# A change to a kernel

A Trainium2 kernel in raw Bass. Each change is traced through the code before it is run; then its result is given, and at the end why.

## The inputs

From the reference program:

~~~python
D_MODEL = 1024
BATCH = 1
SEQ = 256
DEPTH = 4
CHUNK = 64
QBLOCK = 128
ROPE_THETA = 10000.0
EPS = 1e-6
N_MIXERS = 3
N_A = (DEPTH + 2) // 3
N_B = (DEPTH + 1) // 3
N_C = DEPTH // 3
A_WIDTH = D_MODEL
CONV_WIDTH = 3
B_HEADS = 16
B_HEAD_DIM = 64
B_WIDTH = B_HEADS * B_HEAD_DIM
IDX_HEADS = 8
IDX_DIM = 64
IDX_ROPE_DIM = 32
TOPK_MAX = 256
B_IN_COLS = 4 * B_WIDTH + IDX_HEADS * IDX_DIM + IDX_DIM + IDX_HEADS
C_HEADS = 16
C_Q_LORA = 384
C_KV_LORA = 256
C_NOPE = 64
C_ROPE = 32
C_V = 64
C_QK = C_NOPE + C_ROPE
C_WIDTH = C_HEADS * C_V
C_IN_COLS = C_Q_LORA + C_KV_LORA + C_ROPE + C_WIDTH
DEPTH_2 = 2
N_MIXERS_2 = 2
EXPAND = 2
D_INNER = EXPAND * D_MODEL
POOL_WINDOWS = (2, 4, 8, 16)
N_POOL_GROUPS = len(POOL_WINDOWS)
POOL_GROUP_DIM = D_INNER // N_POOL_GROUPS
SB_HEADS = 16
SB_QK_DIM = 64
SB_V_DIM = D_INNER // SB_HEADS
SB_QK_WIDTH = SB_HEADS * SB_QK_DIM
Q_BLOCK = 128
RMS_EPS = 1e-6
N_POOL_LAYERS = (DEPTH_2 + 1) // 2
N_SB_LAYERS = DEPTH_2 // 2
def setup_inputs(seed=0):
    out = dict(first_inputs(seed))
    for name, value in second_inputs(seed + 1).items():
        if name != "x":
            out[name + "_2"] = value
    return out
def setup_inputs(seed=0):
    import zlib
    import numpy as np
    out = dict(_drawn_inputs(seed))
    spreads = {}
    factors = {'b_norm': 2.781,
     'b_q_norm': 8.0,
     'b_k_norm': 8.0,
     'c_norm': 8.0,
     'c_q_lat_norm': 8.0,
     'c_kv_lat_norm': 8.0,
     'c_q_norm': 8.0,
     'c_k_norm': 8.0,
     'norm_g_2': 4.042,
     'pool_scale_2': 7.192,
     'norm_f_2': 2.712}
    for name, (base, spread) in spreads.items():
        noise = np.random.default_rng([zlib.crc32(name.encode()), seed]).standard_normal(out[name].shape)
        drawn = base * np.exp(spread * noise) if base else spread * noise
        out[name] = __import__('jax').numpy.asarray(drawn.astype(out[name].dtype))
    for name, factor in factors.items():
        out[name] = (out[name] * factor).astype(out[name].dtype)
    return out
~~~

## The kernel

This version passes the check below. Parts that the changes do not touch are left out, as marked.

~~~python
from contextlib import ExitStack
import numpy as np
import concourse.bass as bass
from concourse import mybir
F32 = mybir.dt.float32
F32R = mybir.dt.float32r
I32 = mybir.dt.int32
ACT = mybir.ActivationFunctionType
ALU = mybir.AluOpType
ds = bass.ds
P = 128
D = 1024
T = 256
NK = D // P
NT = T // P
SLOT = 4096
EPS = 1e-6
NEG = -1.0e30
HIDDEN = -1.0e38
TAKEN = -3.0e38
TOPK = 64
HEADS = 16
W384 = 384
MAGIC = 12582912.0
TWO_PI = (6.28125, 0.0019350051879882812, float(np.float32(2 * np.pi - 6.28125 - 0.0019350051879882812)))
PI_SAFE = 3.1415925
A0, B0, C0, A1, P0, S0, END = 0, 10, 22, 36, 46, 62, 78
G_A, G_CW, G_CB, G_B, G_C, G_N2, G_NF = 0, 16, 64, 80, 88, 96, 112
G_QL, G_KVL, G_BQ, G_BK, G_CQ, G_CK, G_PS = 120, 123, 125, 126, 127, 128, 129
G_CK1 = 145
G_COLS = 146
C_ID, C_ONE, C_TRI, C_RB, C_RI, C_SEL1, C_SEL2, C_INV = 0, 128, 256, 384, 512, 640, 671, 701
C_COLS = 703
# ... lines 34 to 38 left out
    for col, block, half, used in ((C_RB, 64, 32, 64), (C_RI, 64, 16, 32)):
# ... lines 40 to 57 left out
    head_sel = np.repeat(np.eye(HEADS), 64, 1).astype(np.float32)
    return c, chunk, stick, count.reshape(1, 4 * T), head_sel
class Chain:
    def __init__(self, eng, sem):
        self.eng, self.sem, self.n, self.reg, self.per = eng, sem, 0, None, 0
    def value(self):
        return self.n if self.reg is None else self.reg * self.per + self.n
    def link(self, ins):
        self.n += 1
        ins.then_inc(self.sem, 1)
        self.eng.wait_ge(self.sem, self.value())
    def enter(self, reg, first, per):
        self.reg, self.per, self.n, self.start = reg, per, self.n - first * per, self.n
    def leave(self, trips):
        used = self.n + 0
        self.reg, self.n = None, self.start + trips * self.per
        return used
def build(nc, a, out):
    ctx = ExitStack()
    with ctx:
        base = [16512]
        def at(name, shape, dt, offset):
            return nc.alloc_sbuf_tensor_at(name, shape, dt, offset=offset)
        def put(name, shape, dt=F32):
            n = int(np.prod(shape[1:])) * 4
            offset = base[0]
            base[0] = (offset + n + 31) // 32 * 32
            return at(name, shape, dt, offset)
# ... lines 86 to 90 left out
        xh, xl = put("xh", [P, NK, T], F32R), put("xl", [P, NK, T], F32R)
        yh_at = base[0]
        yh, yl = put("yh", [P, NK, T], F32R), put("yl", [P, NK, T], F32R)
        sqx = at("sqx", [P, NK, T], F32, xh_at)
        sqy = at("sqy", [P, NK, T], F32, yh_at)
        arena_at = base[0]
        arena = put("arena", [P, 48, T])
        tile_bytes = 4 * T
        y2h = at("y2h", [P, NK, T], F32R, arena_at)
        y2l = at("y2l", [P, NK, T], F32R, arena_at + 8 * tile_bytes)
        pad = [at(f"pad{i}", [P, 4, T + 16], F32, arena_at + (16 + 5 * i) * tile_bytes) for i in range(3)]
        ph = at("ph", [P, 4, T], F32R, arena_at + 31 * tile_bytes)
        pl = at("pl", [P, 4, T], F32R, arena_at + 35 * tile_bytes)
        upad = at("upad", [P, T + 2], F32, arena_at + 18 * tile_bytes)
        xrow = at("xrow", [P, NT, D], F32, arena_at)
        grow = at("grow", [P, 2, P], F32, arena_at + 22 * tile_bytes)
        vB = at("vB", [P, NT, 1024], F32, arena_at + 16 * tile_bytes)
        vC = at("vC", [P, NT, 1024], F32, arena_at + 32 * tile_bytes)
        vS = at("vS", [P, NT, 2048], F32, arena_at + 16 * tile_bytes)
        score = at("score", [P, W384], F32, arena_at + 37 * tile_bytes)
        relu = [at(f"relu{i}", [P, W384], F32, arena_at + 37 * tile_bytes + 4 * W384 * (i + 1)) for i in range(2)]
        head_sel = at("head_sel", [HEADS, 64 * HEADS], F32, arena_at + 42 * tile_bytes)
        yrow = at("yrow", [P, NT, D], F32, arena_at + 16 * tile_bytes)
        count = at("count", [P, 4 * T], F32, arena_at + 43 * tile_bytes)
        cst = put("cst", [P, C_COLS])
        ident, ones, tri = (cst[:, c:c + P] for c in (C_ID, C_ONE, C_TRI))
        rotB, rotI = cst[:, C_RB:C_RB + P], cst[:, C_RI:C_RI + P]
        G = put("G", [P, G_COLS])
        table = put("table", [P, 4, T])
        mask = put("mask", [P, W384])
# ... lines 121 to 127 left out
        work = put("work", [P, 6, W384])
        ytmp = put("ytmp", [P, T])
        ropeA = work[:, 0:2, 0:T]
        assert base[0] <= 229344, base[0]
        acc = ctx.enter_context(nc.psum_tensor("acc", [P, 4, 512], F32))
        aux = ctx.enter_context(nc.psum_tensor("aux", [P, 4, 512], F32))
        sems = {}
        def sem(name):
            if name not in sems:
                sems[name] = ctx.enter_context(nc.semaphore(name))
            return sems[name]
# ... lines 139 to 142 left out
        def acc_tile(s, n):
            return acc[:, 2 * s + n // 2, (n % 2) * T:(n % 2) * T + T]
        def logit_buf(h):
            return work[:, (0, 1, 4)[h % 3], :], stat[:, h % 3, :]
        def aux_tile(n):
            return aux[:, n // 2, (n % 2) * T:(n % 2) * T + T]
# ... lines 149 to 156 left out
            shapes[first] = shapes[first + 1] = (4, 1024)
        for first in (P0 + 12, S0 + 12):
            for u in range(first, first + 4):
                shapes[u] = (4, 1024)
        def unit_shape(u):
            return shapes.get(u, (8, 512))
        def half_cut(u):
            k, c = unit_shape(u)
            return (k + 1) // 2 * c, k * c
        FILL = [(0, 0, 8), (1, 0, 8)] + [(f, 4 * half, 4) for f in range(2, 6) for half in range(2)]
        FILLED = (1, 2, 4, 6, 8, 10)
        def free_slot(eng, u):
            eng.wait_ge(lo_ready, 2 * u - 2)
        @block.sync
        def _(sp):
            def load(u, pieces):
                if u >= 2:
                    free_slot(sp, u)
                for dst, src in pieces:
                    sp.dma_start(dst, src).then_inc(landed[u % 2], 16)
            def slot(u, k, c):
                return raw[u % 2][:, 0:k * c].rearrange("p (k c) -> p k c", k=k)
            def rows(w, k0, k, c0, c):
                return w.rearrange("(k p) c -> p k c", p=P)[:, k0:k0 + k, c0:c0 + c]
            def plain(u, w, k0, c0):
                k, c = unit_shape(u)
                if k % 4 == 0:
                    cuts = [(i * k // 4, k // 4, 0, c) for i in range(4)]
                else:
                    cuts = [(0, k, i * c // 4, c // 4) for i in range(4)]
                load(u, [(slot(u, k, c)[:, ka:ka + kn, ca:ca + cn], rows(w, k0 + ka, kn, c0 + ca, cn))
                         for ka, kn, ca, cn in cuts])
            def conv_layer(u0, j):
                src = a["a_w_in"][j].rearrange("(k p) (s c) -> s p k c", p=P, s=4)
                def step(b, f, guard):
                    dst = slot(b, 8, 512)
                    if guard is not None:
                        sp.wait_ge(lo_ready, guard)
                    for s in range(4):
                        sp.dma_start(dst[:, :, s * P:s * P + P], src[s][:, :, ds(f * P, P)])\
                            .then_inc(landed[b], 16)
                if u0 == 0:
                    for b in range(2):
                        step(b, b, None)
                else:
                    for b in range(2):
                        step(b, b, 2 * (u0 + b) - 2)
                with sp.Fori(1, 4) as i:
                    for b in range(2):
                        step(b, i * 2 + b, i * 4 + 2 * (u0 + b) - 2)
                for h in range(2):
                    plain(u0 + 8 + h, a["a_w_out"][j], 4 * h, 0)
            sp.dma_start(cst[:, :], a["constants"]).then_inc(sem("cst_in"), 16)
            for t in range(NT):
                sp.dma_start(xrow[:, t, :], a["x"][0, t * P:(t + 1) * P, :]).then_inc(sem("x_in"), 16)
# ... lines 212 to 242 left out
                plain(S0 + 12 + h, a["sb_w_out_2"][0], 4 * h, 0)
            for t in range(NT):
                sp.wait_ge(sem("row_ready"), 2 * t + 2)
                sp.dma_start(out[0, t * P:(t + 1) * P, :], yrow[:, t, :]).then_inc(sem("stored"), 16)
            sp.wait_ge(sem("stored"), 16 * NT)
        @block.scalar
        def _(act):
            me = Chain(act, sem("act_chain"))
            A = nc.scalar.activation
            act.dma_start(table[:, 3, :].bitcast(I32), a["positions"].broadcast_to([P, T]))\
                .then_inc(sem("pos_in"), 16)
            act.dma_start(mask[:, :], a["chunk_mask"]).then_inc(sem("mask_in"), 16)
            act.dma_start(head_sel[:, :], a["head_sel"]).then_inc(sem("sel_in"), 16)
            act.wait_ge(sem("grow_clear"), 1)
            n = 0
            for col, name, c in ((G_A, "a_norm", 16), (G_CW, "a_conv_w", 48), (G_CB, "a_conv_b", 16),
                                 (G_B, "b_norm", 8), (G_C, "c_norm", 8), (G_N2, "norm_g_2", 16),
                                 (G_NF, "norm_f_2", 8), (G_QL, "c_q_lat_norm", 3), (G_KVL, "c_kv_lat_norm", 2)):
                act.dma_start(grow[col:col + c, 0, :], a[name].rearrange("(n c) -> n c", c=P))\
                    .then_inc(sem("grow_in"), 16)
            for half in range(2):
                act.dma_start(grow[G_BQ:G_BQ + 1, 0, 64 * half:64 * half + 64], a["b_q_norm"])\
                    .then_inc(sem("grow_in"), 16)
                act.dma_start(grow[G_BK:G_BK + 1, 0, 64 * half:64 * half + 64], a["b_k_norm"])\
                    .then_inc(sem("grow_in"), 16)
            act.dma_start(grow[G_CQ:G_CQ + 1, 0, 0:96], a["c_q_norm"]).then_inc(sem("grow_in"), 16)
            act.dma_start(grow[0:1, 1, 0:96], a["c_k_norm"]).then_inc(sem("grow_in"), 16)
            act.dma_start(grow[17:18, 1, 0:64], a["c_k_norm"][:, 0:64]).then_inc(sem("grow_in"), 16)
            act.dma_start(grow[1:17, 1, :], a["pool_scale_2"].rearrange("(n c) -> n c", c=P))\
                .then_inc(sem("grow_in"), 16)
            def split_half(b, lo, hi):
                A(whi[b][:, lo:hi], raw[b][:, lo:hi], ACT.Copy).then_inc(hi_ready, 1)
            def split(u, part=(0, 1)):
                cut, end = half_cut(u)
                if 0 in part:
                    act.wait_ge(landed[u % 2], 64 * (u // 2 + 1))
                    if u >= 2:
                        act.wait_ge(unit_done, u - 1)
                    split_half(u % 2, 0, cut)
                if 1 in part:
                    split_half(u % 2, cut, end)
            def renorm(m, gain):
                if gain is not None:
                    for n in range(NK):
                        act.wait_ge(sem("x_ready"), 4 * m + n // 2 + 1)
                        A(xh[:, n, :], xT[:, n, :], ACT.Copy, scale=G[:, gain + n:gain + n + 1])\
                            .then_inc(sem("xh_ready"), 1)
                for n in range(2):
                    act.wait_ge(sem("x_ready"), 4 * m + 2 * n + 2)
                    A(arena[:, 4 * n:4 * n + 4, :], xT[:, 4 * n:4 * n + 4, :], ACT.Square)\
                        .then_inc(sem("sq_ready"), 1)
            def root(m):
                act.wait_ge(sem("ms_ready"), m + 1)
                A(rT[:, 2:4], rT[:, 0:2], ACT.Sqrt).then_inc(sem("sd_ready"), 1)
            def y_high(count, dst, src):
                act.wait_ge(sem("y_ready"), count)
                A(dst, src, ACT.Copy).then_inc(sem("yh_ready"), 1)
            y_count = [0]
            def conv_layer(u0, m):
                cgS, zr, sz, yA = (arena[:, n, :] for n in (10, 12, 14, 17))
                def step(b, i, j, u):
                    act.wait_ge(unit_done, u + 1)
                    A(cgS, acc_tile(b, 1), ACT.Copy).then_inc(sem("cg_ready"), 1)
                    act.wait_ge(landed[b], i * 64 + 64 * (u0 // 2 + 2))
                    split_half(b, 0, SLOT // 2)
                    act.wait_ge(sem("zr_ready"), ky + j + 1)
                    A(sz, zr, ACT.Silu).then_inc(sem("sz_ready"), 1)
                    split_half(b, SLOT // 2, SLOT)
                    act.wait_ge(sem("y_ready"), y0 + j + 1)
                    A(yh[:, ds(j, 1), :], yA, ACT.Copy).then_inc(sem("yh_ready"), 1)
                y0 = y_count[0]
                ky = 0 if m == 0 else 8
                for b in range(2):
                    step(b, 0, b, u0 + b)
                with act.Fori(1, 4) as i:
                    for b in range(2):
                        step(b, i, i * 2 + b, i * 2 + (u0 + b))
                y_count[0] += 8
                split(u0 + 10)
# ... lines 322 to 327 left out
                act.wait_ge(sem("angle_ready"), n + 1)
# ... lines 329 to 334 left out
            def squares(dst, src, count):
                act.wait_ge(sem("qk_raw"), count)
                A(dst, src, ACT.Square).then_inc(sem("qk_sq"), 1)
            def head_root(count, buf):
                act.wait_ge(sem("hms_ready"), count)
                A(buf, buf, ACT.Sqrt).then_inc(sem("hsd_ready"), 1)
# ... lines 341 to 355 left out
            def values(v, u, n, s):
                act.wait_ge(unit_done, u + 1)
                for t in range(NT):
                    A(v[:, t, 512 * n:512 * n + 512], acc[:, 2 * s + t, :], ACT.Copy,
                      scale=rT[:, 4 + t:5 + t]).then_inc(sem("v_ready"), 1)
# ... lines 361 to 365 left out
            def silu(t, n, count):
                act.wait_ge(sem("z_raw"), count)
                A(arena[:, t:t + n, :], arena[:, t:t + n, :], ACT.Silu).then_inc(sem("z_ready"), 1)
# ... lines 369 to 474 left out
            for i in range(HEADS + 3):
# ... lines 476 to 490 left out
                    A(work[:, 4 + h % 2, :], work[:, h % 2, :], ACT.Exp).then_inc(sem("a_ready"), 1)
                if i in FILLED:
                    if f % 2:
                        silu(32 + 4 * (f // 2 + 1), 4, 9 + f // 2 + 1)
                        nc.scalar.preload_act_table_set("natural_log_exp_and_others")
                    split(S0 + 8 + f)
                if i >= 3:
                    h = i - 3
                    y_count[0] += 1
                    y_high(y_count[0], (yh if h < 8 else xh)[:, h % 8, :], ytmp[:, :])
            split(S0 + 14)
            split(S0 + 15)
            renorm(6, None)
            root(6)
            act.wait_ge(sem("rt_ready"), 7)
            for t in range(NT):
                for c in range(2):
                    act.wait_ge(sem("out_psum"), 2 * t + c + 1)
                    A(yrow[:, t, 512 * c:512 * c + 512], acc[:, 2 * t + c, :], ACT.Copy,
                      scale=rT[:, 4 + t:5 + t]).then_inc(sem("row_ready"), 1)
        @block.vector
        def _(dve):
            me = Chain(dve, sem("dve_chain"))
            V = nc.vector
            TT, TS, STT = V.tensor_tensor, V.tensor_scalar, V.scalar_tensor_tensor
            def split_half(b, lo, hi):
                TT(wlo[b][:, lo:hi], raw[b][:, lo:hi], whi[b][:, lo:hi].bitcast(F32), ALU.subtract)\
                    .then_inc(lo_ready, 1)
            def split(u):
                cut, end = half_cut(u)
                dve.wait_ge(hi_ready, 2 * u + 1)
                split_half(u % 2, 0, cut)
                dve.wait_ge(hi_ready, 2 * u + 2)
                split_half(u % 2, cut, end)
            def renorm(m, gain):
                if m == 0:
                    dve.wait_ge(sem("x_psum"), 1)
                for c in range(4):
                    if m:
                        if c < 3:
                            dve.wait_ge(sem("out_bank"), 3 * (m - 1) + c + 1)
                        else:
                            dve.wait_ge(unit_done, (A0, B0, C0, A1, P0, S0, END)[m])
                    dst = xT[:, 2 * c:2 * c + 2, :]
                    src = aux[:, c, :].rearrange("p (n t) -> p n t", n=2)
                    if m == 0:
                        V.tensor_copy(dst, src).then_inc(sem("x_ready"), 1)
                    else:
                        TT(dst, src, dst, ALU.add).then_inc(sem("x_ready"), 1)
                    if gain is None:
                        continue
                    for n in (2 * c, 2 * c + 1):
                        dve.wait_ge(sem("x_ready"), 4 * m + c + 1)
                        dve.wait_ge(sem("xh_ready"), 8 * m + n + 1)
                        STT(xl[:, n, :], xT[:, n, :], G[:, gain + n:gain + n + 1], xh[:, n, :].bitcast(F32),
                            ALU.mult, ALU.subtract).then_inc(sem("xl_ready"), 1)
            def newton(x, ms, t):
                me.link(TT(t, x, x, ALU.mult))
                me.link(STT(t, t, -0.5, ms, ALU.mult, ALU.mult))
                return STT(x, t, 1.5, x, ALU.add, ALU.mult)
            def factor(m, square=False, spread=True):
                dve.wait_ge(sem("ssq_done"), m + 1)
                TS(rT[:, 0:2], aux[:, 0, 0:2], 1.0 / D, EPS, ALU.mult, ALU.add).then_inc(sem("ms_ready"), 1)
                dve.wait_ge(sem("ms_ready"), m + 1)
                dve.wait_ge(sem("sd_ready"), m + 1)
                me.link(V.reciprocal(rT[:, 4:6], rT[:, 2:4]))
                newton(rT[:, 4:6], rT[:, 0:2], rT[:, 6:8]).then_inc(sem("rt_ready"), 1)
                if not spread:
                    return
                dve.wait_ge(sem("r_psum"), m + 1)
                me.link(V.tensor_copy(r[:, :], aux[:, 1, 0:T]))
                if square:
                    TT(r2[:, :], r[:, :], r[:, :], ALU.mult).then_inc(sem("r2_ready"), 1)
            def two(ap):
                return ap.rearrange("p (n t) -> p n t", n=2)
            rb = r[:, :].rearrange("p (n t) -> p n t", n=1).broadcast_to([P, 2, T])
            def take(u, t, name, scale=None, s=None):
                dve.wait_ge(unit_done, u + 1)
                for c in range(2):
                    src, dst = two(acc[:, 2 * (u % 2 if s is None else s) + c, :]), arena[:, t + 2 * c:t + 2 * c + 2, :]
                    if scale is None:
                        ins = TT(dst, src, rb, ALU.mult)
                    else:
                        ins = STT(dst, src, scale, rb, ALU.mult, ALU.mult)
                ins.then_inc(sem(name), 1)
            dve.wait_ge(sem("g_psum"), 1)
            me.link(V.tensor_copy(G[:, :], acc[:, 0, 0:G_COLS]))
            renorm(0, G_A)
            split(0)
            split(1)
            factor(0, square=True)
            def conv_layer(u0, j2, k):
                cgS, u0t, zr, bgr, sz, c1, g, yA = (arena[:, n, :] for n in (10, 11, 12, 13, 14, 15, 16, 17))
                w0 = G_CW + 24 * j2
                def col(n, j):
                    return G[:, ds(j + n, 1)]
                def step(b, j, u):
                    dve.wait_ge(unit_done, u + 1)
                    TT(zr, acc_tile(b, 3), r[:, :], ALU.mult).then_inc(sem("zr_ready"), 1)
                    dve.wait_ge(sem("cg_ready"), j + (8 * k + 1))
                    TT(u0t, cgS, acc_tile(b, 2), ALU.mult).then_inc(sem("u0_ready"), 1)
                    TT(bgr, acc_tile(b, 0), r[:, :], ALU.mult).then_inc(sem("acc_free"), 1)
                    dve.wait_ge(hi_ready, u * 2 + 5)
                    split_half(b, 0, SLOT // 2)
                    dve.wait_ge(sem("u_ready"), j + (8 * k + 1))
                    me.link(TS(c1, upad[:, 2:T + 2], col(w0 + 16, j), col(G_CB + 8 * j2, j), ALU.mult, ALU.add))
                    me.link(STT(c1, upad[:, 1:T + 1], col(w0 + 8, j), c1, ALU.mult, ALU.add))
                    me.link(STT(c1, upad[:, 0:T], col(w0, j), c1, ALU.mult, ALU.add))
                    dve.wait_ge(hi_ready, u * 2 + 6)
                    split_half(b, SLOT // 2, SLOT)
                    dve.wait_ge(sem("gate_ready"), j + (8 * k + 1))
                    TT(yA, c1, g, ALU.mult).then_inc(sem("y_ready"), 1)
                for b in range(2):
                    step(b, b, u0 + b)
                with dve.Fori(1, 4) as i:
                    me.enter(i, 1, 6)
                    for b in range(2):
                        step(b, i * 2 + b, i * 2 + (u0 + b))
                me.leave(3)
            conv_layer(A0, 0, 0)
            split(A0 + 10)
            dve.wait_ge(sem("pos_in"), 16)
            me.link(V.tensor_copy(arena[:, 0, :], table[:, 3, :].bitcast(I32)))
            for n in range(2):
                ang = arena[:, 1, :]
                me.link(TS(ang, arena[:, 0, :], cst[:, C_INV + n:C_INV + n + 1], None, ALU.mult))
                for s, quarter in ((0, 0.25), (1, 0.0)):
                    k_, w_ = arena[:, 2, :], work[:, 2 * n + s, 0:T]
                    me.link(TS(k_, ang, float(1 / (2 * np.pi)), quarter, ALU.mult, ALU.add))
                    me.link(TS(k_, k_, MAGIC, None, ALU.add))
                    me.link(TS(k_, k_, MAGIC, None, ALU.subtract))
                    me.link(STT(w_, k_, -TWO_PI[0], ang, ALU.mult, ALU.add))
                    me.link(STT(w_, k_, -TWO_PI[1], w_, ALU.mult, ALU.add))
                    me.link(STT(w_, k_, -TWO_PI[2], w_, ALU.mult, ALU.add))
                    if quarter:
                        me.link(TS(w_, w_, float(np.pi / 2), None, ALU.add))
                    TS(w_, w_, -PI_SAFE, PI_SAFE, ALU.max, ALU.min).then_inc(sem("angle_ready"), 1)
            renorm(1, G_B)
            split(B0 + 1)
            factor(1)
            take(B0, 32, "idx_raw")
            split(B0 + 2)
            u = B0 + 1
            dve.wait_ge(unit_done, u + 1)
            TT(arena[:, 36, :], acc_tile(1, 0), r[:, :], ALU.mult).then_inc(sem("idx_raw"), 1)
            for t in range(NT):
# ... lines 637 to 640 left out
            def rope_sin(rows, sin, b):
                n = rope_n[0]
                dve.wait_ge(sem("rot_psum"), n + 1)
                if n >= 2:
                    dve.wait_ge(sem("rope_done"), n - 1)
                TT(work[rows, 2 + n % 2, 0:T], aux[rows, 3, 0:T], sin[rows], ALU.mult)\
                    .then_inc(sem("sin_ready"), 1)
                rope_n[0] += 1
            ALL = slice(0, P)
# ... lines 650 to 671 left out
            def head_mean(count, buf, src, width):
                dve.wait_ge(sem("ssq_heads"), count)
                TS(buf, src, 1.0 / width, EPS, ALU.mult, ALU.add).then_inc(sem("hms_ready"), 1)
            def head_factor(n, sd, ms, t, src, width):
                dve.wait_ge(sem("hsd_ready"), n)
                me.link(V.reciprocal(sd, sd))
                me.link(TS(ms, src, 1.0 / width, EPS, ALU.mult, ALU.add))
                newton(sd, ms, t).then_inc(sem("hr_ready"), 1)
            head_mean(1, work[0:16, 4, 0:T], aux[0:16, 0, 0:T], 64)
            take(B0 + 4, 8, "qk_raw")
            split(B0 + 6)
            head_factor(1, work[0:16, 4, 0:T], r2[0:16, :], ytmp[0:16, :], aux[0:16, 0, 0:T], 64)
            def top64(lo, hi):
                s = score[:, lo:hi]
                me.link(STT(s, mask[:, lo:hi], HIDDEN / NEG, s, ALU.mult, ALU.add))
                for _ in range(TOPK // 8):
                    me.link(V.max(top8[:, :], s))
                    me.link(V.match_replace(s, top8[:, :], s, TAKEN))
                TS(pick[:, lo:hi], s, (HIDDEN + TAKEN) / 2, NEG, ALU.is_gt, ALU.mult).then_inc(sem("picked"), 1)
            top64(0, P)
            take(B0 + 5, 12, "qk_raw")
            split(B0 + 7)
            top64(P, W384)
            def norm_tile(n, tile, rows, gain):
                dve.wait_ge(sem("bc_psum"), n + 1)
                STT(tile, tile, G[rows, gain:gain + 1], aux[rows, 2, 0:T], ALU.mult, ALU.mult)\
                    .then_inc(sem("normed"), 1)
            def rope_group(tiles, rows, gain, sin, bc0, rot_rows):
                for i, tile in enumerate(tiles):
                    norm_tile(bc0 + i, tile, rows, gain)
                    if i:
                        rope_sin(rot_rows, sin, 0)
                rope_sin(rot_rows, sin, 0)
# ... lines 705 to 717 left out
            def gate(t, z0, bank, n):
                dve.wait_ge(sem("pv_done"), n)
                if gate_n[0]:
                    dve.wait_ge(sem("yl_ready"), gate_n[0])
                TT(ytmp[:, :], acc[:, bank, 0:T], arena[:, z0 + t, :], ALU.mult).then_inc(sem("y_ready"), 1)
                gate_n[0] += 1
            gate_n = [8]
# ... lines 725 to 785 left out
            def copy_heads(u, rows, t):
                dve.wait_ge(unit_done, u + 1)
                for c in range(2):
                    ins = V.tensor_copy(arena[rows, t + 2 * c:t + 2 * c + 2, :], two(acc[:, 2 * (u % 2) + c, :])[rows])
                ins.then_inc(sem("qk_raw"), 1)
# ... lines 791 to 833 left out
                    dve.wait_ge(sem("yl_ready"), 32 + g)
# ... lines 835 to 878 left out
            for i in range(HEADS + 3):
                if i < HEADS:
                    dve.wait_ge(sem("z_psum"), i + 1)
                    if i >= 2:
                        dve.wait_ge(sem("a_ready"), i - 1)
                    TT(work[:, i % 2, :], aux[:, i % 2, 0:W384], mask[:, :], ALU.add).then_inc(sem("zs_ready"), 1)
                if i in FILLED:
                    f = FILLED.index(i)
                    if f % 2:
                        take(S0 + 6 + f, 32 + 4 * (f // 2 + 1), "z_raw", s=1)
                if 1 <= i <= HEADS:
                    h = i - 1
                    dve.wait_ge(sem("ln_ready"), h + 1)
                    l = work[:, 2 + h % 2, :]
                    STT(l, work[:, h % 2, :], 0.0, l, ALU.max, ALU.add).then_inc(sem("sp_ready"), 1)
                    dve.wait_ge(sem("c_psum"), h + 1)
                    TT(work[:, h % 2, :], work[:, h % 2, :], aux[:, 2 + h % 2, 0:W384], ALU.subtract)\
# ... lines 896 to 898 left out
                if i >= 3:
                    h = i - 3
                    dve.wait_ge(sem("sb_pv"), h + 1)
                    dve.wait_ge(sem("z_ready"), 9 + h // 4)
                    dve.wait_ge(sem("yl_ready"), gate_n[0])
                    TT(ytmp[:, :], acc[:, h % 2, 0:T], arena[:, 32 + h, :], ALU.mult).then_inc(sem("y_ready"), 1)
                    gate_n[0] += 1
            split(S0 + 14)
            split(S0 + 15)
            renorm(6, None)
            for n in range(NK):
                dve.wait_ge(sem("x_ready"), 24 + n // 2 + 1)
                TS(arena[:, 8 + n, :], xT[:, n, :], G[:, G_NF + n:G_NF + n + 1], None, ALU.mult)\
                    .then_inc(sem("xg_ready"), 1)
            factor(6, spread=False)
        @block.gpsimd
        def _(pool):
            TT = nc.gpsimd.tensor_tensor
            me = Chain(pool, sem("pool_chain"))
            nc.gpsimd.memset(grow[:, :, :], 1.0).then_inc(sem("grow_clear"), 1)
            yl_n = [0]
            def y_low(dst, src, high):
                yl_n[0] += 1
                pool.wait_ge(sem("yh_ready"), yl_n[0])
                TT(dst, src, high.bitcast(F32), ALU.subtract).then_inc(sem("yl_ready"), 1)
            def conv_layer(k):
                cgS, u0t, zr, bgr, sz, c1, g, yA = (arena[:, n, :] for n in (10, 11, 12, 13, 14, 15, 16, 17))
                if k == 1:
                    pool.wait_ge(sem("x_ready"), 13)
                    pool.dma_start(count[:, :], a["counts"].broadcast_to([P, 4 * T])).then_inc(sem("count_in"), 16)
                me.link(nc.gpsimd.memset(upad[:, 0:2], 0.0))
                pool.wait_ge(sem("r2_ready"), k + 1)
                y0 = yl_n[0]
                with pool.Fori(0, 8) as j:
                    pool.wait_ge(sem("u0_ready"), j + (8 * k + 1))
                    TT(upad[:, 2:T + 2], u0t, r2[:, :], ALU.mult).then_inc(sem("u_ready"), 1)
                    pool.wait_ge(sem("acc_free"), j + (8 * k + 1))
                    pool.wait_ge(sem("sz_ready"), j + (8 * k + 1))
                    TT(g, bgr, sz, ALU.mult).then_inc(sem("gate_ready"), 1)
                    pool.wait_ge(sem("yh_ready"), j + (y0 + 1))
                    TT(yl[:, ds(j, 1), :], yA, yh[:, ds(j, 1), :].bitcast(F32), ALU.subtract)\
                        .then_inc(sem("yl_ready"), 1)
                yl_n[0] += 8
            conv_layer(0)
            rope_n = [0]
            def rope(tile, cos, rows, raw_sem, count):
                n = rope_n[0]
                pool.wait_ge(sem(raw_sem), count)
                if n >= 2:
                    pool.wait_ge(sem("rope_done"), n - 1)
                me.link(TT(ropeA[rows, n % 2, :], tile, cos[rows], ALU.mult))
                pool.wait_ge(sem("sin_ready"), n + 1)
                TT(tile, ropeA[rows, n % 2, :], work[rows, 2 + n % 2, 0:T], ALU.add).then_inc(sem("rope_done"), 1)
                rope_n[0] += 1
            ALL, K4, Q4 = slice(0, P), slice(64, 96), slice(0, 96)
            pool.wait_ge(sem("table_ready"), 4)
            for n in range(5):
                rope(arena[:, 32 + n, :], table[:, 2, :], ALL, "idx_raw", 1 if n < 4 else 2)
            for t in range(16):
                rope(arena[:, t, :], table[:, 0, :], ALL, "normed", t + 1)
            def attention_low():
                for t in range(NK):
                    y_low(yl[:, t, :], ytmp[:, :], yh[:, t, :])
            attention_low()
            rope(arena[K4, 39, :], table[:, 2, :], K4, "krg", 1)
            pool.wait_ge(sem("rope_done"), 22)
            nc.gpsimd.tensor_copy(arena[K4, 16:32, :], arena[K4, 39:40, :].broadcast_to([32, 16, T]))\
                .then_inc(sem("kr_spread"), 1)
# ... lines 967 to 969 left out
            conv_layer(1)
            pool.wait_ge(sem("x_ready"), 17)
            for i in range(3):
                ins = nc.gpsimd.memset(pad[i][:, :, 0:16], 0.0)
            ins.then_inc(sem("pad_clear"), 1)
            mid = slice(16, 16 + T)
            for g in range(4):
                pool.wait_ge(sem("ph_ready"), g + 1)
                TT(pl[:, :, :], pad[2][:, :, mid], ph[:, :, :].bitcast(F32), ALU.subtract).then_inc(sem("pl_ready"), 1)
                rows = slice(4 * (g % 2), 4 * (g % 2) + 4)
                hi, lo = (yh, yl) if g < 2 else (y2h, y2l)
                y_low(lo[:, rows, :], pad[1][:, :, mid], hi[:, rows, :])
            pool.dma_start(mask[:, :], a["stick_mask"]).then_inc(sem("stick_in"), 16)
            for h in range(HEADS):
                hi, lo = (yh, yl) if h < 8 else (xh, xl)
                y_low(lo[:, h % 8, :], ytmp[:, :], hi[:, h % 8, :])
            pool.wait_ge(sem("stick_in"), 16)
        @block.tensor
        def _(pe):
            def mm(out_, lhsT, rhs, start, stop=False):
                return nc.tensor.matmul(out_, lhsT, rhs, start=start, stop=stop, skip_group_check=True)
            def three(out_, wh, wl, h, l, start):
                mm(out_, wh, h, start)
                mm(out_, wh, l, False)
                return mm(out_, wl, h, False)
            def w_view(u, k, c):
                return (whi[u % 2][:, 0:k * c].rearrange("p (k c) -> p k c", k=k),
                        wlo[u % 2][:, 0:k * c].rearrange("p (k c) -> p k c", k=k))
            def unit(u, tiles, h, l, before=None, k0=0, first=True, part=None):
                K, C = unit_shape(u)
# ... lines 1000 to 1013 left out
            def in_tiles(s):
                return [(acc_tile(s, n), P * n, P) for n in range(4)]
            def x_wait(m, extra=None):
                def before(k):
                    pe.wait_ge(sem("xl_ready"), 8 * m + k + 1)
                    if k == 6:
                        square_sums(m)
                return before
            def square_sums(m):
                pe.wait_ge(sem("sq_ready"), 2 * m + 2)
                pe.wait_ge(sem("x_ready"), 4 * m + 4)
                for t in range(NT):
                    for n in range(NK):
                        ins = mm(aux[:, 0, t:t + 1], arena[:, n, t * P:t * P + P], ones[:, 0:1],
                                 n == 0 and t == 0)
                ins.then_inc(sem("ssq_done"), 1)
            def spread(m):
                pe.wait_ge(sem("rt_ready"), m + 1)
                for t in range(NT):
                    ins = mm(aux[:, 1, t * P:t * P + P], rT[:, 4 + t:5 + t].broadcast_to([P, P]), ident, True)
                ins.then_inc(sem("r_psum"), 1)
            def out_unit(u, k0, h, l, wait, first):
                unit(u, [(aux_tile(n), P * n, P) for n in range(NK)], h, l, wait, k0=k0, first=first)
            def last_out_unit(u, k0, h, l, before):
                wh, wl = w_view(u, 4, 1024)
                pe.wait_ge(lo_ready, 2 * u + 2)
                before()
                for n in range(NK):
                    c = slice(P * n, P * n + P)
                    for k in range(4):
                        ins = three(aux_tile(n), wh[:, k, c], wl[:, k, c], h[:, k0 + k, :], l[:, k0 + k, :], False)
                    if n % 2 and n < NK - 1:
                        ins.then_inc(sem("out_bank"), 1)
                ins.then_inc(unit_done, 1)
            pe.wait_ge(sem("cst_in"), 16)
            pe.wait_ge(sem("grow_in"), 16 * 17)
            nc.tensor.transpose(acc[:, 0, 0:P], grow[:, 0, :], ident)
            nc.tensor.transpose(acc[:, 0, P:P + 18], grow[0:18, 1, :], ident[0:18, 0:18]).then_inc(sem("g_psum"), 1)
            pe.wait_ge(sem("x_in"), 32)
            for n in range(NK):
                for t in range(NT):
                    ins = nc.tensor.transpose(aux_tile(n)[:, t * P:t * P + P], xrow[:, t, n * P:n * P + P], ident)
            ins.then_inc(sem("x_psum"), 1)
            def out_pair(u, y0):
                out_unit(u, 0, yh, yl, lambda kt: pe.wait_ge(sem("yl_ready"), y0 + kt + 1), True)
                last_out_unit(u + 1, 4, yh, yl, lambda: pe.wait_ge(sem("yl_ready"), y0 + 8))
            def conv_layer(u0, m, k, y0):
                for b in range(2):
                    unit(u0 + b, in_tiles(b), xh, xl, x_wait(m) if b == 0 else None)
                    if b == 0:
                        spread(m)
                whv, wlv = zip(*(w_view(b, 8, 512) for b in range(2)))
                with pe.Fori(1, 4) as i:
                    for b in range(2):
                        pe.wait_ge(sem("acc_free"), i * 2 + (8 * k + b - 1))
                        for kt in range(8):
                            if kt in (0, 4):
                                pe.wait_ge(lo_ready, i * 4 + (2 * (u0 + b) + 1 + kt // 4))
                            for n in range(4):
                                ins = three(acc_tile(b, n), whv[b][:, kt, P * n:P * n + P],
                                            wlv[b][:, kt, P * n:P * n + P], xh[:, kt, :], xl[:, kt, :],
                                            kt == 0 and n % 2 == 0)
                        ins.then_inc(unit_done, 1)
                out_pair(u0 + 8, y0)
            conv_layer(A0, 0, 0, 0)
            unit(B0, in_tiles(0), xh, xl, x_wait(1))
            spread(1)
            u = B0 + 1
# ... lines 1082 to 1092 left out
            def rotate(tile, rot, rows, out_rows, wait, count):
                n = rot_n[0]
                pe.wait_ge(sem(wait), count)
                if n:
                    pe.wait_ge(sem("sin_ready"), n)
                mm(aux[0:out_rows, 3, 0:T], rot[rows, 0:out_rows], tile, True).then_inc(sem("rot_psum"), 1)
                rot_n[0] += 1
            ALL, K4, Q4 = slice(0, P), slice(64, 96), slice(0, 96)
            def taken(name, count):
                pe.wait_ge(sem(name), count)
# ... lines 1103 to 1118 left out
            def head_sums(dst, tiles, count, sel, lo, start, step, last=True):
                pe.wait_ge(sem("qk_sq"), count)
                for i, (tile, rows) in enumerate(tiles):
                    s = cst[rows, sel + lo - step * i:sel + lo - step * i + 16]
                    ins = mm(dst, s, tile, start and i == 0)
                return ins
# ... lines 1125 to 1129 left out
            def v_unit(u, s, k0=0, kn=8):
                wh, wl = w_view(u, 8, 512)
                for k in range(k0, k0 + kn):
                    if k in (0, 4):
                        pe.wait_ge(lo_ready, 2 * u + 1 + k // 4)
                    for t in range(NT):
                        tok = slice(t * P, t * P + P)
                        ins = three(acc[:, 2 * s + t, :], xh[:, k, tok], xl[:, k, tok], wh[:, k, :],
                                    wl[:, k, :], k == 0)
                if k0 + kn == 8:
                    ins.then_inc(unit_done, 1)
# ... lines 1141 to 1145 left out
            def spread_heads(factors, h, heads, m):
                n = bc_n[0]
                if n:
                    pe.wait_ge(sem("normed"), n)
                sel = ident[0:16, h:h + 1].broadcast_to([16, m]) if heads == 1 else head_sel[:, 64 * h:64 * h + P]
                mm(aux[0:m, 2, 0:T], sel, factors, True).then_inc(sem("bc_psum"), 1)
                bc_n[0] += 1
            def rope_group(tiles, factors, heads, rot, rows, m, first):
                for i, (h, tile) in enumerate(tiles):
                    spread_heads(factors, h, heads, m)
                    if i:
                        rotate(tiles[i - 1][1], rot, rows, m, "normed", first + i)
                rotate(tiles[-1][1], rot, rows, m, "normed", first + len(tiles))
            pe.wait_ge(sem("sel_in"), 16)
            def b_group(t0, buf):
                rope_group([(2 * (t % 8), arena[:, t, :]) for t in range(t0, t0 + 4)], work[0:16, buf, 0:T], 2,
                           rotB, ALL, P, t0)
# ... lines 1163 to 1200 left out
            def pair(t0):
                return lambda h: arena[64 * (h % 2):64 * (h % 2) + 64, t0 + h // 2, :]
# ... lines 1203 to 1220 left out
            def lat_wait(k0):
                return lambda k: pe.wait_ge(sem("latl_ready"), k0 + k + 1)
# ... lines 1223 to 1229 left out
            def sums_c(n):
                ins = head_sums(aux[0:16, 0, 0:T], [(sqx[Q4, 4 * (n % 2) + i, :], Q4) for i in range(4)],
                                4 + n + 1, C_SEL1, 15 - 4 * n, n == 0, 1)
                ins.then_inc(sem("ssq_heads"), 1)
            def k_sums_c(n):
                K64 = slice(0, 64)
                if n == 0:
                    pe.wait_ge(sem("kr_sq"), 1)
                    mm(aux[0:16, 0, T:2 * T], ones[K4, 0:16], work[K4, 5, 0:T], True).then_inc(sem("ssq_heads"), 1)
                ins = head_sums(aux[0:16, 0, T:2 * T], [(sqx[K64, 4 * (n % 2) + i, :], K64) for i in range(4)],
                                8 + n + 1, C_SEL1, 15 - 4 * n, False, 1)
                ins.then_inc(sem("ssq_heads"), 1)
# ... lines 1242 to 1304 left out
            for h in range(3):
                src = (yh, yl) if h < 2 else (y2h, y2l)
                out_unit(P0 + 12 + h, 4 * (h % 2), *src,
                         lambda kt, h=h: pe.wait_ge(sem("yl_ready"), 32 + h + 1), h == 0)
            last_out_unit(P0 + 15, 4, y2h, y2l, lambda: pe.wait_ge(sem("yl_ready"), 36))
            unit(S0, in_tiles(0), xh, xl, x_wait(5))
            spread(5)
            unit(S0 + 1, in_tiles(1), xh, xl)
# ... lines 1313 to 1349 left out
                    h = i - 2
                    pe.wait_ge(sem("a_ready"), h + 1)
                    pe.wait_ge(sem("v_ready"), 8 + 2 * (h // 4 + 1))
                    if h >= 2:
                        pe.wait_ge(sem("y_ready"), 36 + h - 1)
                    o, w = acc[:, h % 2, :], work[:, 4 + h % 2, :]
                    mm(o[:, 0:T], vS[:, 0, P * h:P * h + P], w[:, 0:T], True)
                    mm(o[:, P:T], vS[:, 1, P * h:P * h + P], w[:, T:W384], False).then_inc(sem("sb_pv"), 1)
            for h in range(3):
                src = (yh, yl) if h < 2 else (xh, xl)
                out_unit(S0 + 12 + h, 4 * (h % 2), *src,
                         lambda kt, h=h: pe.wait_ge(sem("yl_ready"), 36 + 4 * h + kt + 1), h == 0)
            last_out_unit(S0 + 15, 4, xh, xl, lambda: pe.wait_ge(sem("yl_ready"), 52))
            square_sums(6)
            pe.wait_ge(sem("y_ready"), 52)
            for t in range(NT):
                for c in range(2):
                    for n in range(4 * c, 4 * c + 4):
                        pe.wait_ge(sem("xg_ready"), n + 1)
                        ins = nc.tensor.transpose(acc[:, 2 * t + c, (n % 4) * P:(n % 4) * P + P],
                                                  arena[:, 8 + n, t * P:t * P + P], ident)
                    ins.then_inc(sem("out_psum"), 1)
_INS = ["x", "positions", "a_norm", "a_w_in", "a_conv_w", "a_conv_b", "a_w_out", "b_norm", "b_w_in", "b_q_norm",
# ... lines 1373 to 1375 left out
_FLAT = ["a_norm", "a_conv_w", "a_conv_b", "b_norm", "c_norm", "c_q_lat_norm", "c_kv_lat_norm", "norm_g_2",
         "pool_scale_2", "norm_f_2"]
def kernel(**inputs):
# ... lines 1379 to 1386 left out
    a = {name: nc.dram_tensor("in_" + name, v.shape, mybir.dt.from_np(v.dtype), kind="ExternalInput").ap()
         for name, v in arrays.items()}
    out = nc.dram_tensor("out", (1, T, D), F32, kind="ExternalOutput").ap()
# ... lines 1390 to 1393 left out
~~~

## The check

Each version is built for the chip and then run in the instruction-level simulator with its race detector on. The run must end, and the outputs must be finite and agree with the reference within bounds. A version can fail by a data race, a semaphore race, a deadlock, NaN or inf, wrong values, a read of memory that it has not written, or a refusal by the build. The simulator fills memory that was never written with NaN and refuses most reads of bytes that still belong to an earlier tile.

## Change 1, to the kernel above

~~~diff
--- before.py
+++ after.py
@@ -98,6 +98,8 @@
         tile_bytes = 4 * T
         y2h = at("y2h", [P, NK, T], F32R, arena_at)
         y2l = at("y2l", [P, NK, T], F32R, arena_at + 8 * tile_bytes)
+        ySh = at("ySh", [P, NK, T], F32R, arena_at + 32 * tile_bytes)
+        ySl = [at(f"ySl{i}", [P, 4, T], F32R, arena_at + 8 * i * tile_bytes) for i in range(2)]
         pad = [at(f"pad{i}", [P, 4, T + 16], F32, arena_at + (16 + 5 * i) * tile_bytes) for i in range(3)]
         ph = at("ph", [P, 4, T], F32R, arena_at + 31 * tile_bytes)
         pl = at("pl", [P, 4, T], F32R, arena_at + 35 * tile_bytes)
@@ -163,8 +165,8 @@
         def half_cut(u):
             k, c = unit_shape(u)
             return (k + 1) // 2 * c, k * c
-        FILL = [(0, 0, 8), (1, 0, 8)] + [(f, 4 * half, 4) for f in range(2, 6) for half in range(2)]
-        FILLED = (1, 2, 4, 6, 8, 10)
+        FILL = [(f, 4 * half, 4) for f in range(6) for half in range(2)]
+        FILLED = (2, 4, 6, 8, 10, 12)
         def free_slot(eng, u):
             eng.wait_ge(lo_ready, 2 * u - 2)
         @block.sync
@@ -249,10 +251,6 @@
         def _(act):
             me = Chain(act, sem("act_chain"))
             A = nc.scalar.activation
-            act.dma_start(table[:, 3, :].bitcast(I32), a["positions"].broadcast_to([P, T]))\
-                .then_inc(sem("pos_in"), 16)
-            act.dma_start(mask[:, :], a["chunk_mask"]).then_inc(sem("mask_in"), 16)
-            act.dma_start(head_sel[:, :], a["head_sel"]).then_inc(sem("sel_in"), 16)
             act.wait_ge(sem("grow_clear"), 1)
             n = 0
             for col, name, c in ((G_A, "a_norm", 16), (G_CW, "a_conv_w", 48), (G_CB, "a_conv_b", 16),
@@ -497,7 +495,7 @@
                 if i >= 3:
                     h = i - 3
                     y_count[0] += 1
-                    y_high(y_count[0], (yh if h < 8 else xh)[:, h % 8, :], ytmp[:, :])
+                    y_high(y_count[0], (yh if h < 8 else ySh)[:, h % 8, :], ytmp[:, :])
             split(S0 + 14)
             split(S0 + 15)
             renorm(6, None)
@@ -573,10 +571,10 @@
                     else:
                         ins = STT(dst, src, scale, rb, ALU.mult, ALU.mult)
                 ins.then_inc(sem(name), 1)
+            split(0)
             dve.wait_ge(sem("g_psum"), 1)
             me.link(V.tensor_copy(G[:, :], acc[:, 0, 0:G_COLS]))
             renorm(0, G_A)
-            split(0)
             split(1)
             factor(0, square=True)
             def conv_layer(u0, j2, k):
@@ -609,22 +607,6 @@
                 me.leave(3)
             conv_layer(A0, 0, 0)
             split(A0 + 10)
-            dve.wait_ge(sem("pos_in"), 16)
-            me.link(V.tensor_copy(arena[:, 0, :], table[:, 3, :].bitcast(I32)))
-            for n in range(2):
-                ang = arena[:, 1, :]
-                me.link(TS(ang, arena[:, 0, :], cst[:, C_INV + n:C_INV + n + 1], None, ALU.mult))
-                for s, quarter in ((0, 0.25), (1, 0.0)):
-                    k_, w_ = arena[:, 2, :], work[:, 2 * n + s, 0:T]
-                    me.link(TS(k_, ang, float(1 / (2 * np.pi)), quarter, ALU.mult, ALU.add))
-                    me.link(TS(k_, k_, MAGIC, None, ALU.add))
-                    me.link(TS(k_, k_, MAGIC, None, ALU.subtract))
-                    me.link(STT(w_, k_, -TWO_PI[0], ang, ALU.mult, ALU.add))
-                    me.link(STT(w_, k_, -TWO_PI[1], w_, ALU.mult, ALU.add))
-                    me.link(STT(w_, k_, -TWO_PI[2], w_, ALU.mult, ALU.add))
-                    if quarter:
-                        me.link(TS(w_, w_, float(np.pi / 2), None, ALU.add))
-                    TS(w_, w_, -PI_SAFE, PI_SAFE, ALU.max, ALU.min).then_inc(sem("angle_ready"), 1)
             renorm(1, G_B)
             split(B0 + 1)
             factor(1)
@@ -913,9 +895,13 @@
             factor(6, spread=False)
         @block.gpsimd
         def _(pool):
-            TT = nc.gpsimd.tensor_tensor
+            TT, TS = nc.gpsimd.tensor_tensor, nc.gpsimd.tensor_scalar
             me = Chain(pool, sem("pool_chain"))
             nc.gpsimd.memset(grow[:, :, :], 1.0).then_inc(sem("grow_clear"), 1)
+            pool.dma_start(table[:, 3, :].bitcast(I32), a["positions"].broadcast_to([P, T]))\
+                .then_inc(sem("pos_in"), 16)
+            pool.dma_start(mask[:, :], a["chunk_mask"]).then_inc(sem("mask_in"), 16)
+            pool.dma_start(head_sel[:, :], a["head_sel"]).then_inc(sem("sel_in"), 16)
             yl_n = [0]
             def y_low(dst, src, high):
                 yl_n[0] += 1
@@ -939,6 +925,25 @@
                     TT(yl[:, ds(j, 1), :], yA, yh[:, ds(j, 1), :].bitcast(F32), ALU.subtract)\
                         .then_inc(sem("yl_ready"), 1)
                 yl_n[0] += 8
+            pool.wait_ge(sem("pos_in"), 16)
+            pool.wait_ge(sem("cst_in"), 16)
+            me.link(nc.gpsimd.tensor_copy(arena[:, 24, :], table[:, 3, :].bitcast(I32)))
+            for n in range(2):
+                ang = arena[:, 25, :]
+                me.link(TS(ang, arena[:, 24, :], cst[:, C_INV + n:C_INV + n + 1], None, ALU.mult))
+                for s, quarter in ((0, 0.25), (1, 0.0)):
+                    k_, w_ = arena[:, 26, :], work[:, 2 * n + s, 0:T]
+                    me.link(TS(k_, ang, float(1 / (2 * np.pi)), quarter, ALU.mult, ALU.add))
+                    me.link(TS(k_, k_, MAGIC, None, ALU.add))
+                    me.link(TS(k_, k_, MAGIC, None, ALU.subtract))
+                    src, part_ = ang, arena[:, 27, :]
+                    for part in TWO_PI:
+                        me.link(TS(part_, k_, -part, None, ALU.mult))
+                        me.link(TT(w_, src, part_, ALU.add))
+                        src = w_
+                    if quarter:
+                        me.link(TS(w_, w_, float(np.pi / 2), None, ALU.add))
+                    TS(w_, w_, -PI_SAFE, PI_SAFE, ALU.max, ALU.min).then_inc(sem("angle_ready"), 1)
             conv_layer(0)
             rope_n = [0]
             def rope(tile, cos, rows, raw_sem, count):
@@ -981,8 +986,8 @@
                 y_low(lo[:, rows, :], pad[1][:, :, mid], hi[:, rows, :])
             pool.dma_start(mask[:, :], a["stick_mask"]).then_inc(sem("stick_in"), 16)
             for h in range(HEADS):
-                hi, lo = (yh, yl) if h < 8 else (xh, xl)
-                y_low(lo[:, h % 8, :], ytmp[:, :], hi[:, h % 8, :])
+                hi, lo = (yh[:, h], yl[:, h]) if h < 8 else (ySh[:, h - 8], ySl[h // 4 - 2][:, h % 4])
+                y_low(lo, ytmp[:, :], hi)
             pool.wait_ge(sem("stick_in"), 16)
         @block.tensor
         def _(pe):
@@ -1046,14 +1051,14 @@
                         ins.then_inc(sem("out_bank"), 1)
                 ins.then_inc(unit_done, 1)
             pe.wait_ge(sem("cst_in"), 16)
-            pe.wait_ge(sem("grow_in"), 16 * 17)
-            nc.tensor.transpose(acc[:, 0, 0:P], grow[:, 0, :], ident)
-            nc.tensor.transpose(acc[:, 0, P:P + 18], grow[0:18, 1, :], ident[0:18, 0:18]).then_inc(sem("g_psum"), 1)
             pe.wait_ge(sem("x_in"), 32)
             for n in range(NK):
                 for t in range(NT):
                     ins = nc.tensor.transpose(aux_tile(n)[:, t * P:t * P + P], xrow[:, t, n * P:n * P + P], ident)
             ins.then_inc(sem("x_psum"), 1)
+            pe.wait_ge(sem("grow_in"), 16 * 17)
+            nc.tensor.transpose(acc[:, 0, 0:P], grow[:, 0, :], ident)
+            nc.tensor.transpose(acc[:, 0, P:P + 18], grow[0:18, 1, :], ident[0:18, 0:18]).then_inc(sem("g_psum"), 1)
             def out_pair(u, y0):
                 out_unit(u, 0, yh, yl, lambda kt: pe.wait_ge(sem("yl_ready"), y0 + kt + 1), True)
                 last_out_unit(u + 1, 4, yh, yl, lambda: pe.wait_ge(sem("yl_ready"), y0 + 8))
@@ -1356,10 +1361,10 @@
                     mm(o[:, 0:T], vS[:, 0, P * h:P * h + P], w[:, 0:T], True)
                     mm(o[:, P:T], vS[:, 1, P * h:P * h + P], w[:, T:W384], False).then_inc(sem("sb_pv"), 1)
             for h in range(3):
-                src = (yh, yl) if h < 2 else (xh, xl)
-                out_unit(S0 + 12 + h, 4 * (h % 2), *src,
+                hi, lo = (yh[:, 4 * h:4 * h + 4], yl[:, 4 * h:4 * h + 4]) if h < 2 else (ySh[:, 0:4], ySl[0])
+                out_unit(S0 + 12 + h, 0, hi, lo,
                          lambda kt, h=h: pe.wait_ge(sem("yl_ready"), 36 + 4 * h + kt + 1), h == 0)
-            last_out_unit(S0 + 15, 4, xh, xl, lambda: pe.wait_ge(sem("yl_ready"), 52))
+            last_out_unit(S0 + 15, 0, ySh[:, 4:8], ySl[1], lambda: pe.wait_ge(sem("yl_ready"), 52))
             square_sums(6)
             pe.wait_ge(sem("y_ready"), 52)
             for t in range(NT):
~~~

### Trace

1. Hunks in order.
 - New names `ySh` (arena tiles 32..39), `ySl[0]` (tiles 0..3) and `ySl[1]` (tiles 8..11).
 - `FILL` becomes 12 half entries; `FILLED` becomes (2,4,6,8,10,12).
 - Three DMAs leave ACT.
 - ACT's high part for heads 8..15 goes to `ySh` instead of `xh`.
 - DVE: `split(0)` moves before the `g_psum` wait, and the angle block is removed.
 - Pool: gains the three DMAs and the angle block, in arena 24..27, `work` 0..3 and `angle_ready`. Its low part for heads 8..15 goes to `ySl`.
 - PE: x transposes come before the gain transposes, and the last out units take new operands.

2. Does the Pool angle block overlap live bytes? `xrow` is tiles 0..7, the conv scratch is 10..17, and `upad` is 18 plus 8 bytes of 19. `grow` is [P,2,128] fp32, 1024 bytes, tile 22. `head_sel` is tiles 42..45. Tiles 24..27 are free, and Pool finishes with them before its own `conv_layer(0)`, on which every later phase depends. `vB` (16..23) stops short as well.

3. Its inputs: `table[:, 3, :]` is written by the DMA with `pos_in`, and Pool waits 16. `cst` is waited for with `cst_in` 16. The removed DVE block carried only the `pos_in` wait, and no printed DVE line afterwards reads the positions.

4. Same-engine hazards in that block. Every op but the last clip goes through `me.link`, which waits for its own completion. Trip n=0, s=0: `k_` takes three linked writes, then `part_` and `w_` alternate, linked; the clip is unlinked. The next op writes arena 26 and reads 25, neither touched by the clip. For n=1, `ang` is rewritten after its last read, `TT(w_, src, part_, ALU.add)`, was linked. The four `angle_ready` increments come from one engine, and ACT waits n+1. The positions row could be overwritten by a table only after the final angle, long after the linked copy. The chain counter on Pool has no register mode, so its values stay plain totals.

5. Legality on GpSimd: SBUF operands, fp32 but for the int32 input of the `tensor_copy`, one [P,1] pointer scalar, and mult/add/subtract/max/min. No PSUM is involved. The Trainium skill (GPSIMD Engine Reference) says ordinary elementwise work there is slower, computed in fp32, and bars PSUM. Splitting the multiply and add of one instruction into two fp32 stores costs at most a rounding per part. With k up to about 41 for 256 positions, k times 6.28125 is exact.

6. DMAs on Pool: `sel_in` is still waited for by PE at 16; `mask_in` has its waiter elided. `count` is already loaded by the same kind of broadcast DMA. Each semaphore receives one DMA, so no partial counts mix.

7. PE order at the start: x transposes write `aux`, the gain ones write `acc` bank 0. DVE waits for `g_psum`, copies G (linked), then `x_psum`. ACT's `renorm(0)` reads G after `x_ready` 1, which follows the G copy. Its squares overwrite `xrow` tiles 0..7 after `x_ready` 2, hence after `x_psum`. Unit 0 overwrites `acc` bank 0 only after `xl_ready`, behind the G copy. All ordered.

8. Can `split(0)` first on DVE hang? It waits for `hi_ready` 1 and 2 from ACT's `split(0)`. If ACT ran `renorm(0, G_A)` first, ACT would wait for `x_ready` 1 from a DVE still in `split(0)`: a cycle. ACT's calls sit in the omitted lines before the `angle_ready` wait, so their order is not visible. `split(0)` on ACT itself needs only `landed[0]` 64, so a weights-first order is possible. This remains the open point, not a shown fault.

9. Fill timing. The old list had f=0 at entry 0, f=1 at entry 1 and f=2 at entries 2,3, with `FILLED` one past the last entry: 1, 2, 4. The new list ends f=0 at entry 1, f=1 at 3 and f=5 at 11, giving 2, 4 and 12. The rule holds. `v_unit` increments `unit_done` only when `k0 + kn == 8`, so a halved f=0 counts once.

10. Are fill results in time? Assuming even fills are values: f=0 at i=2, needed by PV of head 4 at i=6; f=4 at i=10, needed by head 12 at i=14. Gates: f=1 lands at i=4 for head 4 (DVE i=7); f=3 at i=8 for head 8 (i=11); f=5 at i=12 for head 12 (i=15). Weights: f=2 reads the slot split by `split(S0 + 8 + f)` with f=0 at i=2, and PE starts it at i=4. Unit S0+13 is split at i=12, before PE leaves the loop. For PE i=11, PV of head 9 waits for `y_ready` 44, set by head 7 at DVE i=10. No cycle.

11. The later fills read `xh`/`xl` through PE i=11, while head 8 formerly wrote `xh` at i=11. That would clash, but head 8 now writes `ySh`, so `xh` stays intact.

12. `ySh` against gate rows. Head 8 writes tile 32, whose last reader is DVE's gate of head 0; `y_ready` 45 follows it in DVE order. Head 12 writes tile 36, gated by head 4. Head 15 writes 39, gated by head 7. The z takes into 36..39 happened at i=4. `vS` covers 16..31, not touched.

13. `ySl` against q and k. Taking pairs in tiles 0..7 and 8..15 at h//2, tiles 0..3 and 8..11 serve heads 0..7. Pool's low part of head 8 waits for `yh_ready`, after `y_ready`, `sb_pv` and head 8's logits, and TensorE matmuls complete in program order per the Trainium skill's "TensorE: Matmul & The Clock Gate". Heads 0..7 were read by then.

14. The tail. ACT's first square overwrites tiles 0..3, which is `ySl[0]`, read by out unit S0+14. It needs `x_ready` 26; DVE gives that after `out_bank` 16 and 17, raised in the last unit S0+15, after S0+14. DVE's `xg` writes tiles 8..15, over `ySl[1]`. They come after the c=3 step of `renorm(6)`, which waits for `unit_done` END, raised by the last matmul of S0+15. Ordered.

15. Indices: h=8..11 gives `ySl[0]` rows 0..3, h=12..15 gives `ySl[1]` rows 0..3. PE reads `ySh[:, 0:4], ySl[0]` for h=2 and `ySh[:, 4:8], ySl[1]` last, k0=0. For h=1, `yh[:, 4:8]` at k0=0 equals the old k0=4. The waits 36+4h+kt+1 match head numbers, 41..44 for h=1. The inner body of `unit` is omitted; no verdict rests on it. Dtypes are F32R on both writers.

16. Weighing: no printed line gives a fault. The riskiest new access is DVE's `xg` over `ySl[1]`, closed by `dve.wait_ge(unit_done, (A0, B0, C0, A1, P0, S0, END)[m])`. The residue is ACT's hidden startup order against the moved `split(0)`, which would be a hang. The forecast is a pass.

Verdict before the run: it passes the check (chance of passing: 80 in 100).

### Result

The version failed with a data race.

~~~text
RaceCondition: Single-core race (core 0)
READ(mask_88) without proper synchronization with prior op WRITE(mask_88) that updates mask_in to 16, but this READ only waited on mask_in >= 0. The prior op is SDMA packets on SWDGE queue 0 (qPoolDynamic) engines 0,1,2,3,4,5,6,7,8,9,10,11,12,13,14,15 (#1 on engine 0).
Prior Instruction I-3657 :  PL DMACopy out=[dt.float32@mask_88_set:[[384, 128], [1, 384]]] in=[dt.float32@in_chunk_mask_set:[[384, 128], [1, 384]]] queue=qPoolDynamic mode=Copy oob_is_err=True cce_op=AluOpType.bypass single_packet=False ant_dge_precooked=False  update:S[mask_in]+=16
Current Instruction I-2047 : DVE TensorScalarPtr out=[dt.float32@score_79_set:[[384, 128], [1, 128]]] in=[dt.float32@mask_88_set:[[384, 128], [1, 128]], 100000000, dt.float32@score_79_set:[[384, 128], [1, 128]]] op0=AluOpType.mult reverse0=False op1=AluOpType.add reverse1=False apply_transpose=False is_tensor_scalar_addr=False is_scalar_tensor_tensor=True is_tensor_tensor_scan=False negate_second_output=False  update:S[dve_chain]++1
~~~

## Trying a fix

The message names the DMA I-3657, which writes `mask` from Pool's queue and raises `mask_in` to 16, and the DVE read I-2047 in `top64`. That read covers 128 columns, so it belongs to `top64(0, P)`, and DVE is ordered only behind `mask_in` 0. No printed line waits for `mask_in`; step 6 took a left-out waiter for granted. Before the change the load shared ACT's queue with the `grow` loads behind it, so the wait for `grow_in` likely covered it through `g_psum`. Change 1 moved `act.dma_start(mask[:, :], a["chunk_mask"])` to Pool and removed that cover. A repair must order the full 16 before the first read. A DVE wait in front of `top64(0, P)` does this on either queue and keeps the move. `pos_in`, `cst_in` and `sel_in` have printed waits in their readers.

~~~diff
--- before.py
+++ after.py
@@ -671,4 +671,5 @@
                     me.link(V.match_replace(s, top8[:, :], s, TAKEN))
                 TS(pick[:, lo:hi], s, (HIDDEN + TAKEN) / 2, NEG, ALU.is_gt, ALU.mult).then_inc(sem("picked"), 1)
+            dve.wait_ge(sem("mask_in"), 16)
             top64(0, P)
             take(B0 + 5, 12, "qk_raw")
~~~

DVE now starts I-2047 only when all 16 increments of the mask load have arrived, and its later mask reads follow in order. The load waits for nothing from DVE, so no cycle arises, and `mask_in` receives one DMA only. No space or chain count changes. What remains is a mask reader on another engine in a left-out line, or a fault in the fills or the reused tiles that this race hid. A pass is more likely. Chance of passing: 79 in 100.

The patched version passed the check.

The run confirms that the wait orders DVE's mask reads behind the load and that no further fault shows in the simulator; the patched version was not run on a chip. The patch cures the fault and keeps all of change 1. It gives up no overlap that the first read may use. That the `grow_in` wait was the old cover is the try's inference, worded as likely, which no run tested alone.

## Why change 1 failed

With no drain between, a reader needs the full completion count of the DMA that wrote its bytes, as the Trainium skill's "DMA: Bandwidth & Descriptors" states, unless that of a later DMA of the same queue on the same SDMA engines stands in for it. Before the change a neighbouring DMA on the old queue likely stood in for that wait. By the same page an increment lands only after the earlier writes of its own SDMA engine, so the later 16-row `grow` loads, which use all 16 engines, can carry that order. A later load on fewer engines would not. On a chip nothing orders the failing pair, yet much work separates issue from read; stale data was not shown by a run.

The trace in hindsight. Step 6 went wrong: "`mask_in` has its waiter elided". The reader is printed in full, and nothing printed just before `top64(0, P)` waits for the load. Asking what had ordered that read would have led to the neighbours on ACT's queue. The step looked at DMAs sharing one semaphore, not at which later DMA of the same queue some engine waits for.

Step 3 asked whether the positions kept their wait, and the same question was owed to the mask. Step 16's "no printed line gives a fault" falls with step 6, since the mask read in `top64` is printed.

Step 8's open point, a hang at the moved `split(0)`, did not occur: the patched version ran to its end. Step 5's bound of about 41 for k assumes positions below 256, which no printed line shows.

To carry over. When a DMA moves to another engine's queue, find each reader of its destination and the wait on that DMA's own semaphore. If none is printed, ask which neighbour on the old queue was standing in for it.
